# A change to a kernel

A Trainium2 kernel in raw Bass. Each change is traced through the code before it is run; then its result is given, and at the end why.

## The inputs

From the reference program:

~~~python
D_MODEL = 1024
BATCH = 1
SEQ = 2048
DEPTH = 2
DEC_BATCH = 1
DEC_SEQ = 64
PAST_LEN = 1024
CHUNK = 64
Q_BLOCK = 128
EPS = 1e-6
ROPE_BASE = 10000.0
MLA_HEADS = 8
QK_NOPE = 64
QK_ROPE = 32
V_HEAD = 64
Q_LORA = 384
KV_LORA = 256
M_HEADS = 4
M_DK = 64
M_DV = 128
G_HEADS = 8
G_DK = 128
G_DV = 128
CONV_W = 4
MIX_A = MLA_HEADS * V_HEAD + M_HEADS * M_DV
MIX_C = G_HEADS * G_DV
G_CONV_CH = 2 * G_HEADS * G_DK + G_HEADS * G_DV
IN_A_SIZES = (Q_LORA, KV_LORA, QK_ROPE, M_HEADS * M_DK, M_HEADS * M_DK, M_HEADS * M_DV,
              M_HEADS, M_HEADS, M_HEADS * M_DV, MIX_A)
IN_C_SIZES = (G_CONV_CH, G_HEADS, G_HEADS, MIX_C)
IN_A_DIM = sum(IN_A_SIZES)
IN_C_DIM = sum(IN_C_SIZES)
kernel_name = 'hybrid_mla_mlstm_gdn_stream_step'
~~~

The reference program's inputs, by name, type and shape:

~~~text
x_prompt: float32 [1, 2048, 1024]
x_sample: float32 [1, 64, 1024]
c_prompt: float32 [1, 1024]
c_sample: float32 [1, 1024]
cache_kv_latent: float32 [1, 1024, 256]
cache_k_rope: float32 [1, 1024, 32]
state_mlstm_C: float32 [1, 4, 64, 128]
state_mlstm_n: float32 [1, 4, 64]
state_mlstm_m: float32 [1, 4]
state_gdn_S: float32 [1, 8, 128, 128]
state_gdn_conv: float32 [1, 3, 3072]
a_w_ada: float32 [1024, 3072]
a_b_ada: float32 [3072]
a_g_norm: float32 [1024]
a_w_in: float32 [1024, 3240]
a_g_q_a: float32 [384]
a_w_q_b: float32 [384, 8, 96]
a_g_kv_a: float32 [256]
a_w_kv_b: float32 [256, 8, 128]
a_b_i: float32 [4]
a_b_f: float32 [4]
a_g_out: float32 [4, 128]
a_w_out: float32 [1024, 1024]
c_w_ada: float32 [1024, 3072]
c_b_ada: float32 [3072]
c_g_norm: float32 [1024]
c_w_in: float32 [1024, 4112]
c_w_conv: float32 [4, 3072]
c_a_log: float32 [8]
c_dt_bias: float32 [8]
c_g_out: float32 [128]
c_w_out: float32 [1024, 1024]
g_final: float32 [1024]
~~~

## The kernel

This version passes the check below. Parts that the changes do not touch are left out, as marked.

~~~python
from contextlib import ExitStack
import concourse.bass as bass
from concourse import mybir
F32 = mybir.dt.float32
ALU = mybir.AluOpType
ACT = mybir.ActivationFunctionType
AXX = mybir.AxisListType.X
P = 128
D = 1024
SEQ = 2048
DEC = 64
PAST = 1024
KD = D // P
NT = SEQ // P
NP = PAST // P
TS = NT
EPS = 1e-6
H, DN, DR, DV = 8, 64, 32, 64
DQ = DN + DR
QL, KVL = 384, 256
# ... lines 21 to 27 stand in the diff
CONST_NAMES = ["ident", "upto", "after", "neg", "diag", "ones"]
BATCHES = [[4 * k + j for j in range(4)] for k in range(NT // 4)] + [[TS]]
SOLVED = 2
def rows(t):
# ... lines 32 to 38 left out
    def link(self, ins):
        self.k += 1
        ins.then_inc(self.sem, 1)
        self.eng.wait_ge(self.sem, self.base + self.k)
# ... lines 43 to 52 left out
class Modulation:
    def __init__(self, nc, ctx, K, pre):
        self.nc, self.K = nc, K
        self.w = [ctx.enter_context(nc.sbuf_tensor(f"{pre}wada{j}", [P, KD, D], F32)) for j in range(2)]
        self.row = ctx.enter_context(nc.sbuf_tensor(pre + "mod_row", [2, 2 * D], F32))
# ... lines 58 to 60 left out
        self.w_in = [nc.alloc_semaphore(f"{pre}wada_in{j}") for j in range(2)]
        self.row_done, self.row_out, self.turned, self.own = (
            nc.alloc_semaphore(pre + n) for n in ("row_done", "row_out", "mod_turned", "mod_own"))
    def load(self, sp, w):
        for j in range(2):
            sp.dma_start(self.w[j][:, :, :], w[:, j * D:(j + 1) * D].rearrange("(k p) n -> p k n", p=P)).then_inc(self.w_in[j], 16)
    def rows(self, pe, j):
        nc = self.nc
        pe.wait_ge(self.w_in[j], 16)
# ... lines 70 to 84 left out
    def rows_out(self, dve, j):
        for q in (2 * j, 2 * j + 1):
            dve.wait_ge(self.row_done, q + 1)
            self.nc.vector.tensor_copy(self.row[:, q * 512:(q + 1) * 512], self.ps_row[q % 2][0:2, :]).then_inc(self.row_out, 1)
    def finish(self, dve):
        nc, K, ch, mt = self.nc, self.K, Chain(dve, self.own), self.mt
# ... lines 91 to 95 left out
        ch.link(nc.vector.tensor_tensor(K["scale"][:, 0, :, :], mt[:, 8:16, :],
                                        K["cols"][:, 40:48].unsqueeze(2).broadcast_to([P, 8, 2]), ALU.mult))
class Past:
    def __init__(self, nc, ctx, K):
        self.nc, self.K = nc, K
        def sb(name, shape):
            return ctx.enter_context(nc.sbuf_tensor("b_" + name, shape, F32))
# ... lines 103 to 107 left out
        self.kT = sb("kT", [DQ, H, PAST])
        self.v = sb("v", [P, NP, H * DV])
        self.pst, self.psv, self.psk = (ctx.enter_context(nc.psum_tensor(f"b_ps{i}", [P, 512], F32)) for i in range(3))
# ... lines 111 to 117 left out
    def store(self, sp, sc):
        for t in range(NP):
# ... lines 120 to 122 left out
            sp.dma_start(sc["pkT"][:, :, t * P:(t + 1) * P], self.kT[:, :, t * P:(t + 1) * P]).then_inc(self.st_k, 16)
        sp.wait_ge(self.st_v, 16 * NP)
        sp.wait_ge(self.st_k, 16 * NP)
    def tensor(self, pe, t):
        nc, ident = self.nc, self.K["consts"][:, 0, :]
        if t == 0:
            pe.wait_ge(self.w_in, 64)
# ... lines 130 to 135 left out
        nc.tensor.transpose(self.pst[:DR, 256:256 + P], self.kr[:, t, :], ident).then_inc(self.turned, 1)
# ... lines 137 to 148 left out
    def vector(self, dve, t):
        nc, kT, psk = self.nc, self.kT, self.psk
# ... lines 151 to 154 left out
        cols = slice(t * P, (t + 1) * P)
# ... lines 156 to 159 left out
        nc.vector.tensor_copy(kT[0:DN, 1:H:2, cols], o[DN:P]).then_inc(self.k_out, 1)
def setup(nc, io, sc, K):
    with ExitStack() as ctx:
        def sb(name, shape):
            return ctx.enter_context(nc.sbuf_tensor(name, shape, F32))
# ... lines 165 to 171 left out
        consts_in, vec_in, bcast_in, cols_done, cols_out, silu_t, silu_done, own, zeroed, zero_set, pad_stored = (
            nc.alloc_semaphore(f"p0_{n}") for n in
            ("consts_in", "vec_in", "bcast_in", "cols_done", "cols_out", "silu_t", "silu_done", "own", "zeroed",
             "zero_set", "pad_stored"))
        block = ctx.enter_context(nc.Block())
        @block.sync
        def _(sp):
            sp.dma_start(K["cs"][:, :, :], io["cos_sin"].rearrange("p (t c) -> p t c", c=DR)).then_inc(consts_in, 16)
# ... lines 180 to 200 left out
        def _(act):
# ... lines 202 to 209 left out
            nc.scalar.activation(tc[:, :], K["cols"][:, 0:16], ACT.Tanh, scale=0.5).then_inc(silu_t, 1)
# ... lines 211 to 214 left out
        def _(pe):
# ... lines 216 to 232 left out
        def _(dve):
            ch = Chain(dve, own)
            dve.wait_ge(cols_done, 2)
            nc.vector.tensor_copy(K["cols"][:, :], ps_vec[:, 0:83]).then_inc(cols_out, 1)
# ... lines 237 to 239 left out
            nc.vector.tensor_tensor(K["silu_c"][:, :], tc[:, :], K["cols"][:, 0:16], ALU.mult).then_inc(silu_done, 1)
# ... lines 241 to 251 left out
        def _(pool):
            nc.gpsimd.memset(K["mif"][:, :, :], 0.0).then_inc(zeroed, 1)
            nc.gpsimd.memset(K["abb"][:, :, :], 0.0).then_inc(zeroed, 1)
# ... lines 255 to 264 left out
def load_wkv(sp, io, wk, wv, loaded):
    w = io["a_w_kv_b"]
    for k in range(2):
        for dst, c0 in ((wk, 0), (wv, DN)):
            sp.dma_start(dst[:, k, :].rearrange("p (h d) -> p h d", d=DN),
                         w[k * P:(k + 1) * P, :, c0:c0 + DN]).then_inc(loaded, 16)
def project_a(nc, io, sc, K):
    with ExitStack() as ctx:
        def sb(name, shape):
            return ctx.enter_context(nc.sbuf_tensor("a_" + name, shape, F32))
        def sem(name):
            return nc.alloc_semaphore("a_" + name)
        w_in = sb("w_in", [P, KD, W_A])
# ... lines 278 to 280 left out
        x = [sb(f"x{u}", [P, D]) for u in range(2)]
        xn = sb("xn", [P, D])
        hT = [sb(f"hT{u}", [P, KD, P]) for u in range(2)]
        junk = sb("junk", [P, D])
        xs = sb("xs", [P, 3])
        ls = sb("ls", [P, 6])
        qa = sb("qa", [P, QL])
        ckr = sb("ckr", [P, KVL + DR])
# ... lines 289 to 293 left out
        kT = sb("kT", [DQ, H, P])
        v = sb("v", [P, H * DV])
        ym = sb("ym", [P, 1024])
        tz = sb("tz", [P, 3, 512])
        gt = sb("gt", [P, 1024])
        CA, CC = D // NT, 3 * D // NT
        w_ada = [sb(f"w_ada{u}", [P, KD, CA + CC]) for u in range(2)]
        b_ada = [sb(f"b_ada{u}", [2, CA + CC]) for u in range(2)]
# ... lines 302 to 309 stand in the diff
            sem(n) for n in ("x_squared", "x_mean", "x_rstd", "x_scaled", "xT_done", "hT_done"))
        lat_squared, lat_mean, lat_rstd, lat_scaled, latT_done, latT_out = (
            sem(n) for n in ("lat_squared", "lat_mean", "lat_rstd", "lat_scaled", "latT_done", "latT_out"))
        roped, krT_done, kT_out, z_tanh, gates_out = (
            sem(n) for n in ("roped", "krT_done", "kT_out", "z_tanh", "gates_out"))
        st_c, st_q, st_k, st_v, st_y, st_g, st_r = (sem("st_" + n) for n in "cqkvygr")
        filled = [sem(f"filled{b}") for b in range(4)]
# ... lines 317 to 323 stand in the diff
        ident = K["consts"][:, 0, :]
        block = ctx.enter_context(nc.Block())
        @block.sync
        def _(sp):
# ... lines 328 to 338 stand in the diff
                    sp.dma_start(w_ada[u][:, :, at:at + n], w[:, cols].rearrange("(k p) n -> p k n", p=P)).then_inc(ada_in[u], 16)
                    sp.dma_start(b_ada[u][:, at:at + n], b[cols].partition_broadcast(2)).then_inc(ada_in[u], 16)
            for u in range(2):
                load_ada(u, u)
            def store(t, u, i, nxt):
                n = rows(t)
                sp.wait_ge(lat_scaled, t + 1)
                out = io["p_kv"][bass.ds(t * P, P), :] if n == P else io["s_kv"]
                sp.dma_start(out, ckr[:n, 0:KVL]).then_inc(st_c, 16)
                b, c = slot("mv", t)
                sp.wait_ge(freed[b], c)
                sp.dma_start(sc["ym"][bass.ds(t * P, n), 0:S_G], ym[:n, :]).then_inc(st_y, 16)
                b, c = slot("v", t)
                sp.wait_ge(freed[b], c)
                sp.wait_ge(roped, t + 1)
                out = io["p_kr"][bass.ds(t * P, P), :] if n == P else io["s_kr"]
                sp.dma_start(out, qf[:n, H, DN:]).then_inc(st_r, 16)
                sp.dma_start(sc["v"][bass.ds(t * P, n), :], v[:n, :]).then_inc(st_v, 16)
                sp.wait_ge(gates_out, t + 1)
                sp.dma_start(sc["ym"][bass.ds(t * P, n), S_G:S_W], gt[:n, :]).then_inc(st_g, 16)
                if n == P:
                    b, c = slot("ada", t)
                    sp.wait_ge(freed[b], c)
                    sp.dma_start(sc["gate"][:, bass.ds(t * CA, CA)], b_ada[u][:, 0:CA]).then_inc(st_ada[u], 16)
                    sp.dma_start(sc["ada"][:, bass.ds(t * CC, CC)], b_ada[u][:, CA:]).then_inc(st_ada[u], 16)
# ... lines 364 to 372 left out
        def _(pool):
# ... lines 374 to 379 left out
            def body(t, u, i, nxt):
# ... lines 381 to 387 left out
                if not isinstance(t, int) or t < NT - 2:
                    pool.dma_start(x[u][:, :], io["x_prompt"][bass.ds((t + 2) * P, P), :]).then_inc(x_in[u], 16)
# ... lines 390 to 393 left out
        def _(pe):
            def turn_x(t):
                n = rows(t)
                pe.wait_ge(x_scaled, t + 1)
                for k in range(KD):
# ... lines 399 to 401 left out
            def claim(name, t):
                b, c = slot(name, t)
                if later(c - 1):
                    pe.wait_ge(freed[b], c - 1)
                return bank[b], filled[b]
            def proj(t, u, name, c0, w):
                n = rows(t)
                o, done = claim(name, t)
                for k in range(KD):
                    mm = nc.tensor.matmul(o[:n, 0:w], hT[u][:, k, :n], w_in[:, k, c0:c0 + w],
                                          start=(k == 0), stop=(k == KD - 1))
# ... lines 413 to 432 stand in the diff
                for k in range(3):
                    nc.tensor.transpose(psp[0][:, k * P:k * P + n], qa[:n, k * P:(k + 1) * P], ident[:n, :n])
                for k in range(2):
                    mm = nc.tensor.transpose(psp[1][:, k * P:k * P + n], ckr[:n, k * P:(k + 1) * P], ident[:n, :n])
                mm.then_inc(latT_done, 1)
                loaded(t, "gate0")
                proj(t, u, "mo", C_MO, 512)
                proj(t, u, "z0", C_Z, 512)
# ... lines 441 to 468 left out
                nc.tensor.transpose(psp[1][:DR, 256:256 + n], qf[:n, H, DN:], ident[:n, :n]).then_inc(krT_done, 1)
# ... lines 470 to 478 left out
        def _(act):
# ... lines 480 to 496 left out
            def take(name, t):
                b, c = slot(name, t)
                act.wait_ge(filled[b], c)
                return bank[b], freed[b]
            square_x(0, 0, 0)
            turned_x(0, 0)
            def body(t, u, i, nxt):
# ... lines 504 to 507 left out
                for name, src, width, col in (("qa", qa, QL, 0), ("ckr", ckr, KVL, 1)):
                    b, c = slot(name, t)
                    act.wait_ge(freed[b], c)
                    ins = nc.scalar.activation(junk[:n, 0:width], src[:n, 0:width], ACT.Square,
                                               scale=float(width) ** -0.5, accum_out=ls[:n, col:col + 1])
# ... lines 513 to 527 left out
                nc.scalar.activation(tz[:n, 0, :], o[:n, :], ACT.Tanh, scale=0.5).then_inc(free, 1)
                o, free = take("z0", t)
                nc.scalar.activation(tz[:n, 1, :], o[:n, :], ACT.Tanh, scale=0.5).then_inc(z_tanh, 1)
                for half in range(2):
                    o, free = take(f"q{half}", t)
                    nc.scalar.activation(qf[:n, half * 4:half * 4 + 4, :],
                                         o[:n, 0:384].rearrange("p (h d) -> p h d", d=DQ), ACT.Copy,
                                         scale=float(DQ) ** -0.5).then_inc(free, 1)
# ... lines 536 to 540 left out
                nc.scalar.activation(tz[:n, 2, :], o[:n, :], ACT.Tanh, scale=0.5).then_inc(z_tanh, 1)
# ... lines 542 to 549 left out
                act.wait_ge(freed[b], c)
                act.dma_start(sc["qT"][:, :, bass.ds(t * P, n)], qT[:, :, :n]).then_inc(st_q, 16)
                act.wait_ge(kT_out, t + 1)
                act.dma_start(sc["kT"][:, :, bass.ds(t * P, n)], kT[:, :, :n]).then_inc(st_k, 16)
            tile_rounds(act, body)
        @block.vector
        def _(dve):
            ch = Chain(dve, dve_own, 14)
            def scale_x(t, u):
                n = rows(t)
                dve.wait_ge(x_squared, t + 1)
                nc.vector.tensor_scalar(xs[:n, 1:2], xs[:n, 0:1], EPS, None, ALU.add).then_inc(x_mean, 1)
# ... lines 562 to 565 left out
            def take(name, t):
                b, c = slot(name, t)
                dve.wait_ge(filled[b], c)
                return bank[b], freed[b]
            scale_x(0, 0)
            def body(t, u, i, nxt):
                n = rows(t)
                ch.round(t)
                if nxt is not None:
                    scale_x(nxt, 1 - u)
                o, free = take("qa", t)
                nc.vector.tensor_copy(qa[:n, :], o[:n, 0:QL]).then_inc(free, 1)
# ... lines 578 to 583 stand in the diff
                dve.wait_ge(lat_rstd, t + 1)
# ... lines 585 to 593 stand in the diff
                                                    K["cols"][:, 48 + k:49 + k], None, ALU.mult))
                nc.vector.tensor_copy(cT[:, :, :n],
                                      psp[1][:, 0:256].rearrange("p (k n) -> p k n", n=P)[:, :, :n]).then_inc(latT_out, 1)
                b, c = slot("mo", t)
                dve.wait_ge(freed[b], c)
                dve.wait_ge(z_tanh, 2 * t + 1)
                if later(t):
                    dve.wait_ge(st_g, 16 * t)
                ch.link(nc.vector.tensor_scalar(tz[:n, 0:2, :], tz[:n, 0:2, :], 1.0, 0.5, ALU.add, ALU.mult))
                ch.link(nc.vector.tensor_tensor(tz[:n, 0, :], tz[:n, 0, :], K["g_mout"][:n, :], ALU.mult))
                o, free = take("z0", t)
                nc.vector.tensor_tensor(gt[:n, 0:512], tz[:n, 1, :], o[:n, :], ALU.mult).then_inc(free, 1)
# ... lines 606 to 609 left out
                ch.link(nc.vector.tensor_copy(qf[:n, H, DN:], ckr[:n, KVL:]))
                for half in range(2):
                    b, c = slot(f"q{half}", t)
                    dve.wait_ge(freed[b], c)
# ... lines 614 to 621 left out
                nc.vector.tensor_tensor(x2, rt[:n, 2], rt[:n, 3], ALU.add).then_inc(roped, 1)
# ... lines 623 to 627 left out
                nc.vector.tensor_copy(kT[0:DN, 1:H:2, :n], o[DN:P]).then_inc(free, 1)
                dve.wait_ge(z_tanh, 2 * (t + 1))
                ch.link(nc.vector.tensor_scalar(tz[:n, 2, :], tz[:n, 2, :], 1.0, 0.5, ALU.add, ALU.mult))
                o, free = take("z1", t)
                nc.vector.tensor_tensor(gt[:n, 512:], tz[:n, 2, :], o[:n, :], ALU.mult).then_inc(free, 1)
                b, c = slot("z1", t)
                dve.wait_ge(freed[b], c)
                nc.vector.tensor_tensor(gt[:n, 512:], gt[:n, 512:], tz[:n, 0, :], ALU.mult).then_inc(gates_out, 1)
                dve.wait_ge(krT_done, t + 1)
                nc.vector.tensor_copy(kT[DN:DQ, :, :n],
                                      psp[1][:DR, 256:256 + n].unsqueeze(1).broadcast_to([DR, H, n])).then_inc(kT_out, 1)
                if n == P:
                    o, free = take("ada", t)
                    dve.wait_ge(ada_in[u], 64 * (i + 1))
                    nc.vector.tensor_tensor(b_ada[u][:, :], o[0:2, 0:CA + CC], b_ada[u][:, :], ALU.add).then_inc(free, 1)
            tile_rounds(dve, body)
def attend(nc, io, sc, K):
    with ExitStack() as ctx:
        def sb(name, shape):
            return ctx.enter_context(nc.sbuf_tensor("c_" + name, shape, F32))
        def sem(name):
            return nc.alloc_semaphore("c_" + name)
        HALF = 8
        kT = sb("kT", [DQ, H, SEQ + DEC])
# ... lines 652 to 722 left out
        def width(t, j):
# ... lines 724 to 726 left out
        block = ctx.enter_context(nc.Block())
        @block.sync
        def _(sp):
# ... lines 730 to 735 left out
            def load_s_keys(h):
                sp.dma_start(kT[:, h, PAST:2 * PAST], sc["pkT"][:, h, :]).then_inc(s_keys_in[h], 16)
# ... lines 738 to 764 left out
        def _(pool):
# ... lines 766 to 795 left out
        def _(pe):
            def scores(s):
# ... lines 798 to 805 left out
                for i in range(pieces[t]):
                    if before_at[s, i]:
                        pe.wait_ge(expd, before_at[s, i])
                    c0, c1 = i * HALF * P, min((i + 1) * HALF * P, keys[t])
# ... lines 810 to 907 left out
        def _(act):
# ... lines 909 to 919 left out
            for s in STEPS:
                gates(s)
                mine = copies(s - 1, 1) if 1 <= s <= N else []
                for i in range(2):
                    if i < len(mine):
                        copy_turned(act, copy, s - 1, mine[i])
                    if s < N and i < pieces[head(s)[0]]:
# ... lines 927 to 932 left out
                        c0, c1 = i * HALF * P, min((i + 1) * HALF * P, keys[t])
# ... lines 934 to 945 left out
        def _(dve):
# ... lines 947 to 994 left out
            for s in STEPS:
                gates(s)
                if s < N:
                    t, h = head(s)
                    n = rows(t)
                    for i in range(pieces[t]):
                        dve.wait_ge(scored, piece_no[s, i])
                        c0, c1 = i * HALF * P, min((i + 1) * HALF * P, keys[t])
# ... lines 1003 to 1036 left out
def mlstm(nc, io, sc, K):
    with ExitStack() as ctx:
        def sb(name, shape):
            return ctx.enter_context(nc.sbuf_tensor("m_" + name, shape, F32))
        def sem(name):
            return nc.alloc_semaphore("m_" + name)
# ... lines 1043 to 1054 left out
        kT = sb("kT", [MK, MH, P])
# ... lines 1056 to 1063 left out
        bank = [ctx.enter_context(nc.psum_tensor(f"m_bank{i}", [P, 512], F32)) for i in range(8)]
        filled = [sem(f"filled{b}") for b in range(8)]
        freed = [sem(f"freed{b}") for b in range(8)]
        (w_in, own, e_ready, qw_ready, kw_ready, h_mean, h_rstd, h_ready, x1_ready, out_stored) = (
            sem(n) for n in ("w_in", "own", "e_ready", "qw_ready", "kw_ready", "h_mean", "h_rstd", "h_ready", "x1_ready",
                             "out_stored"))
# ... lines 1070 to 1095 left out
        def take(eng, name, t):
            done(eng, name, t)
            return bank[BANK[name]], freed[BANK[name]]
        def used(eng, name, t):
            eng.wait_ge(freed[BANK[name]], count[name, t])
        def by_head(ap, n, width=P):
# ... lines 1102 to 1104 left out
        block = ctx.enter_context(nc.Block())
        @block.sync
        def _(sp):
# ... lines 1108 to 1147 left out
        def _(pool):
# ... lines 1149 to 1153 left out
        def _(pe):
# ... lines 1155 to 1253 left out
        def _(act):
# ... lines 1255 to 1257 left out
            def turned(t):
# ... lines 1259 to 1262 left out
                split_heads(kT, o[:, 2 * P:], rows(t), MK ** -0.5).then_inc(free, 1)
# ... lines 1264 to 1292 left out
        def _(dve):
# ... lines 1294 to 1331 left out
            def heads(t):
# ... lines 1333 to 1348 left out
                nc.vector.tensor_scalar(ms[:n, 4:8], ms[:n, 0:4], 1.0 / MV, EPS, ALU.mult, ALU.add).then_inc(h_mean, 1)
# ... lines 1350 to 1357 left out
            def state(t):
# ... lines 1359 to 1362 left out
                for half, name in enumerate(("CA", "CB")):
                    o, free = take(dve, name, t)
                    nc.vector.tensor_tensor(C[s][:, 2 * half:2 * half + 2, :], C[s][:, 2 * half:2 * half + 2, :],
                                            o[0:MK, 0:2 * (MV + 1)].rearrange("p (h v) -> p h v", v=MV + 1), ALU.add).then_inc(free, 1)
# ... lines 1367 to 1370 left out
            for t in range(TILES):
# ... lines 1372 to 1380 left out
                if t == 1:
                    dve.wait_ge(w_in, 48)
# ... lines 1383 to 1387 left out
def project_c(nc, io, sc, K):
    with ExitStack() as ctx:
        def sb(name, shape):
            return ctx.enter_context(nc.sbuf_tensor("d_" + name, shape, F32))
        def sem(name):
# ... lines 1393 to 1398 stand in the diff
        xn = [sb(f"xn{u}", [P, D]) for u in range(2)]
        xs = sb("xs", [P, 3])
        hT = [sb(f"hT{u}", [P, KD, W]) for u in range(2)]
        past = [sb(f"past{s}", [P, 3, NB]) for s in range(2)]
        prow = sb("prow", [3 * NB, P])
        mrow = sb("mrow", [32, P])
        xb = [sb(f"xb{u}", [P, 3 + W]) for u in range(2)]
        cv = sb("cv", [P, W])
# ... lines 1407 to 1414 stand in the diff
        psc = ctx.enter_context(nc.psum_tensor("d_psc", [P, 512], F32))
        filled = [sem(f"filled{b}") for b in range(3)]
        freed = [sem(f"freed{b}") for b in range(3)]
# ... lines 1418 to 1423 left out
        (headed, tailed, convolved, tanhed, silu_done, z_tanh, own) = (
            sem(n) for n in ("headed", "tailed", "convolved", "tanhed", "silu_done", "z_tanh", "own"))
# ... lines 1426 to 1429 left out
        st_z = sem("st_z")
        ident = K["consts"][:, 0, :]
        parts = [(c, c + 4 * P) for c in range(0, GC, 4 * P)] + [(GC, W_C)]
        w_sem = [sem(f"w_in{j}") for j in range(len(parts))]
        ROUNDS = [[TS]] + [list(range(r, r + 4)) for r in range(0, NT, 4)]
        xtiles = [t for r in ROUNDS for t in r]
        class Item:
            def __init__(self, kind, r, a=0, b=0):
                self.kind, self.r, self.a, self.b = kind, r, a, b
                self.n = DEC if r == 0 else P
                self.tiles = len(ROUNDS[r]) if r is not None else 0
                self.w = self.n * self.tiles
        work, late = [Item("norm", 0), Item("norm", 1, 0), Item("x", 0)], []
        def put_block(r, b):
            turn = Item("turn", r, b)
            turn.block = Item("block", r, b)
            work.append(turn.block)
            late.append(turn)
            while len(late) > (2 if r <= 1 else 1):
                work.append(late.pop(0))
        for j in range(4):
            if j < 3:
                work.append(Item("norm", 1, j + 1))
            put_block(0, j)
            work.append(Item("x", 1, j))
# ... lines 1455 to 1462 stand in the diff
                    put_block(0, b + 4)
                starts, ends = (range(19, 23), range(20, 24)) if r == 1 else (range(3, 19, 5), range(5, 21, 5))
                if r + 1 < len(ROUNDS) and b in ends:
                    work.append(Item("x", r + 1, ends.index(b)))
                if r + 1 < len(ROUNDS) and b in starts:
                    work.append(Item("norm", r + 1, starts.index(b)))
                if b % 2 == 1 and (r > 1 or b > 8):
                    work.append(rest.pop(0))
                if r == 1 and b == 22:
                    work.append(Item("tails", 0))
            if r == 1 or r == len(ROUNDS) - 1:
                work += rest
                rest = []
        work += late + [Item("tails", len(ROUNDS) - 1)]
        blocks = [w for w in work if w.kind == "block"]
        turns = [w for w in work if w.kind == "turn"]
# ... lines 1479 to 1485 stand in the diff
        for k, w in enumerate(banked):
            w.bank, w.held = k % 3, k // 3 + 1
        wide = [w for w in turns if w.a < 2 * GH]
# ... lines 1489 to 1493 left out
        rounds_x = {r: sum(len(ROUNDS[y]) for y in range(r + 1)) for r in range(len(ROUNDS))}
        block = ctx.enter_context(nc.Block())
# ... lines 1496 to 1502 left out
        def _(sp):
            sp.dma_start(prow[:, :], io["state_gdn_conv"].rearrange("j (b p) -> (j b) p", p=P)).then_inc(past_in, 16)
            for s in range(2):
                sp.dma_start(mrow[16 * s:16 * s + 16, :], sc["ada"][s, 0:2 * D].rearrange("(b p) -> b p", p=P)).then_inc(past_in, 16)
# ... lines 1507 to 1509 left out
                sp.wait_ge(x_scaled, k - AHEAD + 1)
                load_x(sp, k)
            for w in work:
# ... lines 1513 to 1519 stand in the diff
                if w.a < 2 * GH:
                    u = w.k % 2
                    sp.wait_ge(silu_done, w.k + 1)
# ... lines 1523 to 1533 left out
            sp.wait_ge(st_z, 16 * len(zs))
        @block.gpsimd
        def _(pool):
            nc.gpsimd.memset(past[PROMPT][:, :, :], 0.0).then_inc(past_zero, 1)
            pool.wait_ge(past_zero, 1)
            for w in work:
                if w.kind == "norm":
# ... lines 1541 to 1546 left out
                elif w.kind == "block":
# ... lines 1548 to 1554 left out
                    pool.wait_ge(freed[w.bank], w.held)
# ... lines 1556 to 1558 left out
        @block.tensor
        def _(pe):
            pe.wait_ge(past_in, 48)
            nc.tensor.transpose(psc[:, 128:160], mrow[:, :], ident[0:32, 0:32])
# ... lines 1563 to 1569 stand in the diff
                        pe.wait_ge(freed[w.bank], w.held - 1)
                    o = bank[w.bank]
                if w.kind == "x":
                    pe.wait_ge(x_scaled, w.k + 1)
                    for k in range(KD):
# ... lines 1575 to 1579 left out
                elif w.kind == "block":
                    if w.a == 0:
                        pe.wait_ge(hT_done, 2 * rounds_x[w.r])
                    for k in range(KD):
# ... lines 1584 to 1594 stand in the diff
                        u = w.v % 2
                        pe.wait_ge(silu_done, w.k + 1)
                        if w.v >= 2:
                            pe.wait_ge(turned_out[u], w.v // 2)
# ... lines 1599 to 1601 left out
                elif w.kind == "tails":
# ... lines 1603 to 1609 left out
        def _(act):
            last = len(parts) - 1
            def load_w(*which):
                for j in which:
                    c0, c1 = parts[j]
                    act.dma_start(w_in[:, :, c0:c1], io["c_w_in"][:, c0:c1].rearrange("(k p) n -> p k n", p=P)).then_inc(w_sem[j], 16)
# ... lines 1616 to 1620 left out
            for w in work:
# ... lines 1622 to 1633 left out
                elif w.kind == "x":
# ... lines 1635 to 1637 left out
                    for k in range(KD):
                        if k % 4 == 0:
                            act.wait_ge(xT_done, 2 * w.k + 1 + k // 4)
                        ins = nc.scalar.activation(hT[w.r % 2][:, k, w.a * P:w.a * P + n], pst[k // 4][:, k % 4, :n],
                                                   ACT.Identity, bias=K["shift"][:, 1, k, s:s + 1],
                                                   scale=K["scale"][:, 1, k, s:s + 1])
                        if k % 4 == 3:
                            ins.then_inc(hT_done, 1)
                elif w.kind == "block":
                    u = w.k % 2
                    act.wait_ge(filled[w.bank], w.held)
# ... lines 1649 to 1651 left out
                    nc.scalar.activation(xb[u][:, 3:3 + w.w], bank[w.bank][:, 0:w.w], ACT.Copy).then_inc(freed[w.bank], 1)
                    act.wait_ge(convolved, w.k + 1)
                    act.wait_ge(tailed, w.k + 1)
                    nc.scalar.activation(xb[u][:, 3:3 + w.w], cv[:, 0:w.w], ACT.Tanh).then_inc(tanhed, 1)
                elif w.kind == "z":
                    act.wait_ge(filled[w.bank], w.held)
# ... lines 1658 to 1664 stand in the diff
                    if w.a < 2 * GH:
                        for j in range(w.tiles):
                            t = ROUNDS[w.r][j]
                            ch.link(nc.scalar.activation(junk[:n, :], tok[u][:n, j, :], ACT.Square, accum_out=K["ss"][:n, t, w.a - GH:w.a - GH + 1]))
# ... lines 1669 to 1671 left out
                elif w.kind == "tails":
# ... lines 1673 to 1682 left out
        def _(dve):
# ... lines 1684 to 1688 left out
            nc.vector.scalar_tensor_tensor(K["scale"][:, 1, :, :], mt[:, 8:16, :], 1.0,
                                           K["cols"][:, 75:83].unsqueeze(2).broadcast_to([P, 8, 2]), ALU.add, ALU.mult).then_inc(mod_set, 1)
            nc.vector.tensor_copy(past[SAMPLE][:, :, :], psc[:, 0:3 * NB].rearrange("p (j b) -> p j b", b=NB)).then_inc(past_set, 1)
            dve.wait_ge(wconv_half, 1)
            for w in work:
                n = w.n
                if w.kind == "norm":
                    dve.wait_ge(x_squared, w.k + 1)
                    nc.vector.tensor_scalar(xs[:n, 1:2], xs[:n, 0:1], EPS, None, ALU.add).then_inc(x_mean, 1)
                    dve.wait_ge(x_rstd, w.k + 1)
                    nc.vector.tensor_scalar(xn[w.k % 2][:n, :], x[w.k % AHEAD][:n, :], xs[:n, 2:3], None, ALU.mult).then_inc(x_scaled, 1)
                elif w.kind == "block":
# ... lines 1701 to 1704 left out
                    dve.wait_ge(freed[w.bank], w.held)
                    tap = [K["wconv"][:, j * NB + w.a:j * NB + w.a + 1] for j in range(CW)]
                    ch.link(nc.vector.tensor_scalar(cv[:, 0:w.w], xb[u][:, 0:w.w], tap[0], None, ALU.mult))
                    for j in range(1, CW):
                        ins = nc.vector.scalar_tensor_tensor(cv[:, 0:w.w], xb[u][:, j:j + w.w], tap[j],
                                                             cv[:, 0:w.w], ALU.mult, ALU.add)
# ... lines 1711 to 1717 left out
                            dve.wait_ge(turned[last.v % 2], last.v // 2 + 1)
                        if last.a < 2 * GH:
                            dve.wait_ge(st_s[u], 16 * last.stored)
# ... lines 1721 to 1735 stand in the diff
        self.nc, self.pre, self.batches = nc, pre, batches
        flat = self.SQ * self.SQ + self.SQ
        def sb(name, shape):
            return ctx.enter_context(nc.sbuf_tensor(pre + name, shape, F32))
# ... lines 1740 to 1745 left out
        self.own, self.T_ready, self.TT_ready, self.st_T, self.st_TT = (
            nc.alloc_semaphore(pre + n) for n in ("solve_own", "T_ready", "TT_ready", "st_T", "st_TT"))
# ... lines 1748 to 1773 left out
        self.ch = Chain(dve, self.own)
# ... lines 1775 to 1832 left out
def local(nc, io, sc, K):
    with ExitStack() as ctx:
        def sb(name, shape):
            return ctx.enter_context(nc.sbuf_tensor("l_" + name, shape, F32))
        def sem(name):
            return nc.alloc_semaphore("l_" + name)
        GR = range(2)
        TILES = NT + 1
        LOADS = 3
        kT, qT = ([sb(f"{n}{v}", [P, GH, P]) for v in range(LOADS)] for n in ("kT", "qT"))
# ... lines 1843 to 1850 left out
        bank = [ctx.enter_context(nc.psum_tensor(f"l_bank{i}", [P, 512], F32)) for i in range(8)]
        filled = [sem(f"filled{b}") for b in range(8)]
        freed = [sem(f"freed{b}") for b in range(8)]
        par_d, par_a, own, decayed, masked, squared, next_in, cleared = (
            sem(n) for n in ("par_d", "par_a", "own", "decayed", "masked", "squared", "next_in", "cleared"))
        kT_in, qT_in = ([sem(f"{n}_in{v}") for v in range(LOADS)] for n in ("kT", "qT"))
# ... lines 1857 to 1863 left out
        use = {key: k for k, key in enumerate(order)}
        def claim(pe, name, i):
            k = use[name, i]
            if k >= 8:
                pe.wait_ge(freed[k % 8], k // 8)
            return bank[k % 8], filled[k % 8]
        def done(eng, name, i):
            k = use[name, i]
            eng.wait_ge(filled[k % 8], k // 8 + 1)
        def take(eng, name, i):
            done(eng, name, i)
            return bank[use[name, i] % 8], freed[use[name, i] % 8]
        def used(eng, name, i):
            k = use[name, i]
            eng.wait_ge(freed[k % 8], k // 8 + 1)
# ... lines 1879 to 1884 left out
        block = ctx.enter_context(nc.Block())
        @block.sync
        def _(sp):
# ... lines 1888 to 1941 left out
        def _(pe):
# ... lines 1943 to 1981 left out
        def _(act):
# ... lines 1983 to 2021 left out
        def _(pool):
# ... lines 2023 to 2031 left out
        def _(dve):
            ch = Chain(dve, own)
            NTH = [P, NT + 1, GH]
            ch.link(nc.vector.tensor_tensor(u16[:, :, 0:GH], K["abb"][:, :, 0:GH], K["dt_b"].unsqueeze(1).broadcast_to(NTH), ALU.add))
            ch.link(nc.vector.tensor_scalar(u16[:, :, GH:], K["abb"][:, :, GH:], -1.0, None, ALU.mult))
# ... lines 2037 to 2045 left out
            o, _ = take(dve, "sums", 0)
# ... lines 2047 to 2077 left out
def recur(nc, io, sc, K):
    with ExitStack() as ctx:
        def sb(name, shape):
            return ctx.enter_context(nc.sbuf_tensor("r_" + name, shape, F32))
        def sem(name):
            return nc.alloc_semaphore("r_" + name)
# ... lines 2084 to 2087 left out
        kT, TT, Tc, nA = K["n_kT"], K["n_TT"], K["n_Tc"], K["n_nA"]
# ... lines 2089 to 2091 left out
        S = [sb("S0", [P, GH, P]), K["S_sample"]]
# ... lines 2093 to 2103 left out
        bank = [ctx.enter_context(nc.psum_tensor(f"r_bank{i}", [P, 512], F32)) for i in range(8)]
        filled = [sem(f"filled{b}") for b in range(8)]
        freed = [sem(f"freed{b}") for b in range(8)]
        kT_in, qT_in, lv_in, aT_in, kv_in, z_in, x_in = (
            [sem(f"{n}_in{u}") for u in range(2)] for n in ("kT", "qT", "lv", "aT", "kv", "z", "x"))
# ... lines 2109 to 2136 left out
        def take(eng, name, t):
            done(eng, name, t)
            return bank[BANK[name]], freed[BANK[name]]
# ... lines 2140 to 2160 left out
        block = ctx.enter_context(nc.Block())
        @block.sync
        def _(sp):
# ... lines 2164 to 2229 left out
        def _(pe):
# ... lines 2231 to 2344 left out
        def _(act):
# ... lines 2346 to 2407 left out
        def _(pool):
# ... lines 2409 to 2448 left out
        def _(dve):
# ... lines 2450 to 2538 left out
        io[name] = io[name][0]
# ... lines 2540 to 2543 left out
        sc = {"ym": scratch("ym", (T, S_W)), "v": scratch("v", (T, H * DV)), "kT": scratch("kT", (DQ, H, T)),
              "qT": scratch("qT", (DQ, H, T)), "pv": scratch("pv", (PAST, H * DV)),
              "pkT": scratch("pkT", (DQ, H, PAST)), "x1": scratch("x1", (T, D)),
              "mix": scratch("mix", (T, D)), "qkv": scratch("qkv", (SEQ + P, GC)), "z": scratch("z", (T, D)), "gate": scratch("gate", (2, D)), "ada": scratch("ada", (2, 3 * D)),
              "g_T": scratch("g_T", ((NT + 1) * 32, 1024)), "g_TTd": scratch("g_TTd", ((NT + 1) * 32, 1024))}
# ... lines 2549 to 2551 left out
        K = {}
# ... lines 2553 to 2599 left out
def kernel(**inputs):
# ... lines 2601 to 2604 left out
    arrays, io = {}, {}
    consts, cs = shape_tables()
    for name, a in [(n, inputs[n]) for n in INPUTS] + [("consts", consts), ("cos_sin", cs)]:
        a = _np.ascontiguousarray(a)
        arrays[f"in_{name}"] = a
        io[name] = nc.dram_tensor(f"in_{name}", a.shape, mybir.dt.from_np(a.dtype), kind="ExternalInput").ap()
    for name, shape in OUTPUTS:
        io[name] = nc.dram_tensor(f"out_{name}", shape, F32, kind="ExternalOutput").ap()
# ... lines 2613 to 2615 left out
~~~

## The check

Each version is built for the chip and then run in the instruction-level simulator with its race detector on. The run must end, and the outputs must be finite and agree with the reference within bounds. A version can fail by a data race, a semaphore race, a deadlock, NaN or inf, wrong values, a read of memory that it has not written, or a refusal by the build. The simulator fills memory that was never written with NaN and refuses most reads of bytes that still belong to an earlier tile. The race detector takes semaphore waits and drains, with what follows from them, as order. Queue order serves between TensorE's matmuls and transposes, except in the row-tile case below; on another engine it does not order a compute instruction's write after an earlier compute instruction's read, whatever the distance. It also counts as data races, when nothing orders them, two engines on one PSUM bank and 32-partition quadrant, reads included; two matmuls from different row tiles of one tiling mode into one bank and quadrant; and two Pool instructions in which different Q7 cores both read or both write the same 16 partitions, the cores being counted from each operand's start partition. A wait on an engine's compute instruction covers its earlier compute instructions. Most reads of SBUF or PSUM bytes last written under another tensor's name are refused, padding included.

## Change 1, to the kernel above

~~~diff
--- before.py
+++ after.py
@@ -21,7 +21,8 @@
 MH, MK, MV = 4, 64, 128
 GH, GD, GC = 8, 128, 3072
 CW = 4
-C_Q, C_KV, C_MQ, C_MV, C_G, C_MO, C_Z, W_A = 0, 384, 672, 1184, 1696, 1704, 2216, 3240
+C_Q, C_KV, C_G, C_MQ, C_MV, C_MO, C_Z, W_A = 0, 384, 672, 680, 1192, 1704, 2216, 3240
+D_MQ, D_G = 672, 1696
 W_C = GC + 2 * GH + GH * GD
 S_MQ, S_MK, S_MV, S_G, S_W = 0, 256, 512, 1024, 2048
 PROMPT, SAMPLE = 0, 1
@@ -302,8 +303,9 @@
         pst = [ctx.enter_context(nc.psum_tensor(f"a_pst{i}", [P, 4, P], F32)) for i in range(2)]
         psp = [ctx.enter_context(nc.psum_tensor(f"a_psp{i}", [P, 512], F32)) for i in range(2)]
         bank = [ctx.enter_context(nc.psum_tensor(f"a_bank{i}", [P, 512], F32)) for i in range(4)]
-        PARTS = {"latent": (C_Q, C_MQ), "mlstm": (C_MQ, C_MO), "gate0": (C_MO, C_Z + 512), "gate1": (C_Z + 512, W_A)}
+        PARTS = {"latent": (C_Q, C_G), "mlstm": (C_MQ, C_MO), "gate0": (C_MO, C_Z + 512), "gate1": (C_Z + 512, W_A)}
         part_in = {name: sem(f"{name}_in") for name in PARTS}
+        part_dmas = {name: 32 if name == "latent" else 16 for name in PARTS}
         weights_in = sem("weights_in")
         x_in = [sem(f"x_in{u}") for u in range(2)]
         x_squared, x_mean, x_rstd, x_scaled, xT_done, hT_done = (
@@ -317,7 +319,7 @@
         freed = [sem(f"freed{b}") for b in range(4)]
         act_own, dve_own = sem("act_own"), sem("dve_own")
         ada_in, st_ada = ([sem(f"{n}{u}") for u in range(2)] for n in ("ada_in", "st_ada"))
-        SLOTS = ["qa", "ckr", "mqk", "mv", "gif", "mo", "z0", "q0", "q1", "v", "kT", "z1", "qT0", "qT1", "ada"]
+        SLOTS = ["qa", "ckr", "mqk", "mv", "mo", "z0", "q0", "q1", "v", "kT", "z1", "qT0", "qT1", "ada"]
         def slot(name, t):
             s = SLOTS.index(name)
             return s % 4, t * (len(SLOTS[s % 4::4])) + s // 4 + 1
@@ -328,11 +330,15 @@
             names = list(PARTS)
             for name, (c0, c1) in PARTS.items():
                 if name in names[2:]:
-                    sp.wait_ge(part_in[names[names.index(name) - 2]], 16)
+                    sp.wait_ge(part_in[names[names.index(name) - 2]], part_dmas[names[names.index(name) - 2]])
                 if name == "gate1":
                     sp.dma_start(wq[:, :, :], io["a_w_q_b"].rearrange("(k p) h d -> p k (h d)", p=P)).then_inc(weights_in, 16)
                     load_wkv(sp, io, wk, wv, weights_in)
-                sp.dma_start(w_in[:, :, c0:c1], io["a_w_in"][:, c0:c1].rearrange("(k p) n -> p k n", p=P)).then_inc(part_in[name], 16)
+                s0 = D_MQ if name == "mlstm" else c0
+                sp.dma_start(w_in[:, :, c0:c1], io["a_w_in"][:, s0:s0 + c1 - c0].rearrange("(k p) n -> p k n", p=P)).then_inc(part_in[name], 16)
+                if name == "latent":
+                    sp.dma_start(w_in[:, :, C_G:C_G + 8],
+                                 io["a_w_in"][:, D_G:D_G + 8].rearrange("(k p) n -> p k n", p=P)).then_inc(part_in[name], 16)
             def load_ada(t, u):
                 for w, b, c0, at, n in ((io["a_w_ada"], io["a_b_ada"], 2 * D, 0, CA), (io["c_w_ada"], io["c_b_ada"], 0, CA, CC)):
                     cols = bass.ds(c0 + t * n, n)
@@ -413,20 +419,19 @@
                 mm.then_inc(done, 1)
             def loaded(t, name):
                 if isinstance(t, int) and t == 0:
-                    pe.wait_ge(part_in[name], 16)
+                    pe.wait_ge(part_in[name], part_dmas[name])
             turn_x(0)
             def body(t, u, i, nxt):
                 n = rows(t)
                 pe.wait_ge(hT_done, 2 * (t + 1))
                 loaded(t, "latent")
                 proj(t, u, "qa", C_Q, QL)
-                proj(t, u, "ckr", C_KV, KVL + DR)
+                proj(t, u, "ckr", C_KV, KVL + DR + 8)
                 if nxt is not None:
                     turn_x(nxt)
                 loaded(t, "mlstm")
                 proj(t, u, "mqk", C_MQ, 512)
                 proj(t, u, "mv", C_MV, 512)
-                proj(t, u, "gif", C_G, 8)
                 pe.wait_ge(lat_scaled, t + 1)
                 if later(t):
                     pe.wait_ge(kT_out, t)
@@ -578,6 +583,8 @@
                 o, free = take("ckr", t)
                 if later(t):
                     dve.wait_ge(st_c, 16 * t)
+                nc.vector.tensor_tensor(K["mif"][:n, bass.ds(t, 1), :].rearrange("p a g -> p (a g)"),
+                                        o[:n, KVL + DR:KVL + DR + 8], K["b_if"][:n, :], ALU.add)
                 nc.vector.tensor_copy(ckr[:n, :], o[:n, 0:KVL + DR]).then_inc(free, 1)
                 dve.wait_ge(lat_squared, t + 1)
                 nc.vector.tensor_scalar(ls[:n, 2:4], ls[:n, 0:2], EPS, None, ALU.add).then_inc(lat_mean, 1)
@@ -585,9 +592,6 @@
                 ch.link(nc.vector.tensor_scalar(qa[:n, :], qa[:n, :], ls[:n, 4:5], None, ALU.mult))
                 nc.vector.scalar_tensor_tensor(ckr[:n, 0:KVL], ckr[:n, 0:KVL], ls[:n, 5:6], K["g_kv"][:n, :],
                                                ALU.mult, ALU.mult).then_inc(lat_scaled, 1)
-                o, free = take("gif", t)
-                nc.vector.tensor_tensor(K["mif"][:n, bass.ds(t, 1), :].rearrange("p a g -> p (a g)"),
-                                        o[:n, 0:8], K["b_if"][:n, :], ALU.add).then_inc(free, 1)
                 dve.wait_ge(latT_done, t + 1)
                 for k in range(3):
                     ch.link(nc.vector.tensor_scalar(qaT[:, k, :n], psp[0][:, k * P:k * P + n],
@@ -1393,6 +1397,8 @@
             return nc.alloc_semaphore("d_" + name)
         NB = GC // P
         W = 4 * P
+        AB = 2 * GH
+        THIRDS = [(0, 352), (352, 696), (696, AB + D)]
         w_in = sb("w_in", [P, KD, W_C])
         AHEAD, FEW = 3, 5
         x = [sb(f"x{u}", [P, D]) for u in range(AHEAD)]
@@ -1407,8 +1413,8 @@
         sl = [sb(f"sl{u}", [P, W]) for u in range(2)]
         junk = sb("junk", [P, P])
         ts = [sb(f"ts{u}", [P, 4, P]) for u in range(2)]
-        tz = sb("tz", [P, 512])
-        zo = sb("zo", [P, 512])
+        tz = sb("tz", [P, 352])
+        zo = sb("zo", [P, 352])
         pst = [ctx.enter_context(nc.psum_tensor(f"d_pst{i}", [P, 4, P], F32)) for i in range(2)]
         bank = [ctx.enter_context(nc.psum_tensor(f"d_bank{i}", [P, 512], F32)) for i in range(3)]
         tok = [ctx.enter_context(nc.psum_tensor(f"d_tok{i}", [P, 4, P], F32)) for i in range(2)]
@@ -1455,8 +1461,7 @@
         rest = []
         for r in range(1, len(ROUNDS)):
             for q in (0, 1) if r == 1 else (r,):
-                rest += [Item("z", q, j, half) for j in range(len(ROUNDS[q])) for half in range(2)] + \
-                        [Item("ab", q, j) for j in range(len(ROUNDS[q]))]
+                rest += [Item("z", q, j, third) for j in range(len(ROUNDS[q])) for third in range(3)]
             for b in range(NB):
                 put_block(r, b)
                 if r == 1 and b + 4 < NB:
@@ -1479,7 +1484,11 @@
         xs_items = [w for w in work if w.kind == "x"]
         norms = [w for w in work if w.kind == "norm"]
         zs = [w for w in work if w.kind == "z"]
-        banked = [w for w in work if w.kind in ("block", "z", "ab")]
+        banked = [w for w in work if w.kind in ("block", "z")]
+        def gate_columns(w):
+            c0, c1 = THIRDS[w.b]
+            skip = AB if w.b == 0 else 0
+            return skip, slice(c0 + skip - AB, c1 - AB), c1 - c0 - skip
         for group in (blocks, turns, xs_items, norms, zs):
             for k, w in enumerate(group):
                 w.k = k
@@ -1513,7 +1522,8 @@
                 if w.kind == "z":
                     row = ROUNDS[w.r][w.a] * P
                     sp.wait_ge(freed[w.bank], w.held)
-                    sp.dma_start(sc["z"][row:row + w.n, w.b * 512:(w.b + 1) * 512], zo[:w.n, :]).then_inc(st_z, 16)
+                    _, cols, m = gate_columns(w)
+                    sp.dma_start(sc["z"][row:row + w.n, cols], zo[:w.n, 0:m]).then_inc(st_z, 16)
                 if w.kind != "turn":
                     continue
                 t0 = ROUNDS[w.r][0]
@@ -1563,7 +1573,7 @@
             nc.tensor.transpose(psc[:, 0:3 * NB], prow[:, :], ident[0:3 * NB, 0:3 * NB]).then_inc(pastT, 1)
             for w in work:
                 n = w.n
-                if w.kind in ("block", "z", "ab"):
+                if w.kind in ("block", "z"):
                     if w.r == 0:
                         pe.wait_ge(w_sem[w.a // 4 if w.kind == "block" else -1], 16)
                     if w.held > 1:
@@ -1584,11 +1594,11 @@
                         mm = nc.tensor.matmul(o[:, 0:w.w], w_in[:, k, w.a * P:(w.a + 1) * P], hT[w.r % 2][:, k, 0:w.w],
                                               start=(k == 0), stop=(k == KD - 1))
                     mm.then_inc(filled[w.bank], 1)
-                elif w.kind in ("z", "ab"):
-                    c0, width = (GC + 16 + w.b * 512, 512) if w.kind == "z" else (GC, 16)
+                elif w.kind == "z":
+                    c0, c1 = THIRDS[w.b]
                     for k in range(KD):
-                        mm = nc.tensor.matmul(o[:n, 0:width], hT[w.r % 2][:, k, w.a * P:w.a * P + n],
-                                              w_in[:, k, c0:c0 + width], start=(k == 0), stop=(k == KD - 1))
+                        mm = nc.tensor.matmul(o[:n, 0:c1 - c0], hT[w.r % 2][:, k, w.a * P:w.a * P + n],
+                                              w_in[:, k, GC + c0:GC + c1], start=(k == 0), stop=(k == KD - 1))
                     mm.then_inc(filled[w.bank], 1)
                 elif w.kind == "turn":
                     if w.a >= GH:
@@ -1658,7 +1668,8 @@
                     if w.k >= 1:
                         z = zs[w.k - 1]
                         act.wait_ge(freed[z.bank], z.held)
-                    nc.scalar.activation(tz[:n, :], bank[w.bank][:n, :], ACT.Tanh, scale=0.5).then_inc(z_tanh, 1)
+                    skip, _, m = gate_columns(w)
+                    nc.scalar.activation(tz[:n, 0:m], bank[w.bank][:n, skip:skip + m], ACT.Tanh, scale=0.5).then_inc(z_tanh, 1)
                 elif w.kind == "turn" and w.a >= GH:
                     u = w.v % 2
                     act.wait_ge(turned[u], w.v // 2 + 1)
@@ -1721,15 +1732,15 @@
                     nc.vector.scalar_tensor_tensor(sl[u][:, 0:w.w], xb[u][:, 3:3 + w.w], 1.0, cv[:, 0:w.w],
                                                    ALU.add, ALU.mult).then_inc(silu_done, 1)
                 elif w.kind == "z":
+                    skip, _, m = gate_columns(w)
                     dve.wait_ge(z_tanh, w.k + 1)
-                    ch.link(nc.vector.tensor_scalar(tz[:n, :], tz[:n, :], 1.0, 0.5, ALU.add, ALU.mult))
+                    if w.b == 0:
+                        nc.vector.tensor_copy(K["abb"][:n, ROUNDS[w.r][w.a], :], bank[w.bank][:n, 0:AB])
+                    ch.link(nc.vector.tensor_scalar(tz[:n, 0:m], tz[:n, 0:m], 1.0, 0.5, ALU.add, ALU.mult))
                     if w.k >= 1:
                         dve.wait_ge(st_z, 16 * w.k)
-                    nc.vector.tensor_tensor(zo[:n, :], bank[w.bank][:n, :], tz[:n, :], ALU.mult).then_inc(freed[w.bank], 1)
-                elif w.kind == "ab":
-                    dve.wait_ge(filled[w.bank], w.held)
-                    t = ROUNDS[w.r][w.a]
-                    nc.vector.tensor_copy(K["abb"][:n, t, :], bank[w.bank][:n, 0:16]).then_inc(freed[w.bank], 1)
+                    nc.vector.tensor_tensor(zo[:n, 0:m], bank[w.bank][:n, skip:skip + m], tz[:n, 0:m],
+                                            ALU.mult).then_inc(freed[w.bank], 1)
 class Solver:
     SQ, NB = 32, 4
     def __init__(self, nc, ctx, pre, batches, bufs):
~~~

### Trace

1. The hunks, in order.
- Constants: `C_G` moves to 672, `C_MQ` to 680, `C_MV` to 1192; `D_MQ`, `D_G` are new DRAM offsets.
- `PARTS`/`part_dmas`: latent is now (0,672), mlstm (680,1704); latent counts 32.
- `SLOTS` loses "gif": 14 names over four banks.
- SP weight load: source offset `s0`, an extra 8-column DMA, waits through `part_dmas`.
- PE: `loaded` uses `part_dmas`, "ckr" is 296 wide, the gif projection is gone.
- DVE: the `mif` add moves before the `ckr` copy; the gif take is gone.
- project_c: `AB`, `THIRDS`; `tz`, `zo` shrink to 352; z items come in thirds; `ab` items vanish; `gate_columns`; SP, PE, ACT and DVE arms follow.

2. Columns of the first weight. The sizes 384, 256, 32, 256, 256, 512, 4, 4, 512, 1024 give DRAM starts 672 for mlstm q, 1184 for v, 1696 for the gates, 1704 for mo, 2216 for z. Latent loads 0:672 to 0:672. The extra DMA loads 1696:1704 to 672:680. Mlstm has `s0`=672 and length 1024, so 672:1696 lands in 680:1704, with v at 680+512=1192=`C_MV`. gate0 and gate1 keep c0. Every column 0:3240 is written once, and the two latent destinations are disjoint.

3. Can a latent wait pass early? Two DMAs add 16 each to `part_in["latent"]`. PE waits for 32 and SP, before gate0, waits for `part_dmas`["latent"]=32. No printed wait asks 16 of it, so no partial mixture satisfies a wait. gate1 waits 16 on mlstm, which has one DMA. The Trainium skill's DMA page says that only the full count means the data landed; 32 is the full count of both.

4. The ckr projection. `C_KV`=384 with width 256+32+8=296 covers w_in 384:680, the gates being the last 8. It takes 296 fp32, under the 512 of one bank. DVE reads 288:296 for `mif` and 0:288 for `ckr`. The add has one PSUM input and `K["b_if"]` in SBUF, legal for VectorE. It follows `take("ckr")`, hence `filled`. It carries no increment, but the next DVE instruction increments `freed`, and a wait on that covers the add, so PE's reuse of the bank is ordered after both reads. The add writes only `mif`, so no DVE neighbour depends on it.

5. Slots with 14 names: bank 0 has qa, mo, v, qT1; bank 1 ckr, z0, kT, ada; bank 2 mqk, q0, z1; bank 3 mv, q1, qT0. At t=0 mo is bank 0 count 2 and waits freed[0]>=1, which is qa. At t=5 ckr is bank 1 count 21 and waits 20, ada of t=4. At t=5 mqk has count 16 and waits 15, z1 of t=4. At t=16 ada is skipped (n=64); its count 68 is the last on bank 1, and no later claim needs it. Each claim waits for the preceding free, so the increments of one `freed` are serial though engines differ.

6. Is there a new cycle? Within a tile, mo now waits for qa, z0 for ckr, q0 for mqk, q1 for mv: each consumer used to be required at the same claim or earlier in the sequence. The pairs mo→v, z0→kT, q0→z1, q1→qT0, v→qT1, kT→ada are as before. Across tiles, qa(t+1) waits for qT1(t) and ckr(t+1) for ada(t). DVE's ada ends body t and needs only PE's ada(t) and `ada_in`; nothing there needs PE work of t+1. No cycle appears.

7. Did a lost wait guard something? Does ACT's write of `tz[:,0]` at mo(t) still follow DVE's last read of it at t-1? mo(t) is filled after freed[0] from qa(t), a DVE instruction of body t behind the `gates_out` product of t-1; PE also waits `lat_scaled` t+1. Closed. Does overwriting hT[1-u] still follow PE(t-1)? `turn_x(nxt)` is queued on PE after ckr(t), and its `xT_done` covers earlier PE reads. `psp` is guarded by `lat_scaled` and `kT_out`. gif's free after `lat_scaled` gave PE nothing that its own `lat_scaled` wait lacks.

8. `Chain(dve, dve_own, 14)` has a fixed base per round. The gif add was never a link and the moved add is none either, so 14 stays right.

9. project_c thirds: widths 352, 344, 344. `gate_columns` gives b=0: skip 16, columns 0:336, m=336; b=1: 336:680, m=344; b=2: 680:1024, m=344. They cover 1024 exactly. PE reads w_in GC+0:352, GC+352:696, GC+696:1040, and W_C-GC=1040. `tz` and `zo` at 352 hold m.

10. Item counts: round 0 had 2+1=3 per tile, now 3; round 1 had 8+4=12, now 12. `rest` has 15 at r=1: eight pops (b=9..23), then seven flushed. r=2..4: 12 items, 12 pops at odd b. Positions and bank rotation are unchanged. Round 0's three items come at b=9,11,13, before x(2) rewrites hT[0] at b=20; that rewrite waits `xT_done`, which follows them on PE.

11. One z item, k=0: PE waits `w_sem[-1]` for the last part, which contains the AB columns, and fills the bank. ACT reads 16:352 into `tz`. DVE waits z_tanh>=1, copies 0:16 to `abb`, scales `tz` by a link, multiplies and frees. Do ACT and DVE meet in the bank? The `abb` copy stands after the `z_tanh` wait, so ACT has finished. The free on the product covers the copy. For k=25 ACT waits z 24's free before rewriting `tz`, and DVE waits st_z>=400 before rewriting `zo`, so stores are serial. The end value is 16*51=816, and SP's wait uses len(zs).

12. Could the extra z items deadlock? ACT z(k) needs DVE z(k-1), which needs SP's store z(k-2). SP walks the same `work` order and its printed turn waits concern earlier blocks, so dependencies point backwards. `abb` row t is written on :n only, the rest comes from the setup memset, and the readers are in later blocks.

13. Weighing: no fault was found. The riskiest access is DVE's `abb` copy from a bank ACT also reads, closed by `dve.wait_ge(z_tanh, w.k + 1)`; next is the unsignalled `mif` add, closed by the `freed` increment of the copy behind it. Some unprinted waits remain in the bodies, but those that the changed slots touch are looked up by name. The forecast is a pass.

Verdict before the run: it passes the check (chance of passing: 90 in 100).

### Result

The version passed the check. It also gave the right result on a Trainium2 chip.

## Why change 1 passed

A near version failed with a data race:

~~~text
PsumBankConflict: PSUM bank conflict (core 0): DVE READ(d_bank0) and the earlier Activation READ(d_bank0) both use PSUM bank 2, partitions 0-31, and nothing orders them: the earlier instruction is Activation instruction #1127 and engine DVE is only synchronized with Activation instructions through #1124.
Prior Instruction I-15256 : ACT Activation wait:S[d_filled0]>=9 out=[dt.float32@d_tz_set:[[352, 64], [1, 336]]] in=[dt.float32@d_bank0_set+16:[[512, 64], [1, 336]], 0, 0.5, 0] func=ActivationFunctionType.Tanh  update:S[d_z_tanh]++1
[cut]
~~~

From that version to this one:

~~~diff
--- before.py
+++ after.py
@@ -1734,8 +1734,7 @@
                 elif w.kind == "z":
                     skip, _, m = gate_columns(w)
+                    dve.wait_ge(z_tanh, w.k + 1)
                     if w.b == 0:
-                        dve.wait_ge(filled[w.bank], w.held)
                         nc.vector.tensor_copy(K["abb"][:n, ROUNDS[w.r][w.a], :], bank[w.bank][:n, 0:AB])
-                    dve.wait_ge(z_tanh, w.k + 1)
                     ch.link(nc.vector.tensor_scalar(tz[:n, 0:m], tz[:n, 0:m], 1.0, 0.5, ALU.add, ALU.mult))
                     if w.k >= 1:
~~~

The easiest place to break is DVE's new small copy out of the z bank. The first of each tile's three z items now carries the 16 `AB` columns. ACT reads columns 16:352 of that bank for the Tanh, and DVE reads 0:16 for `K["abb"]`. The columns are disjoint, but both engines read the same PSUM bank on the same partitions.

In this version `dve.wait_ge(z_tanh, w.k + 1)` stands above the `if w.b == 0:` copy. ACT's Tanh is the instruction that raises `z_tanh`, so its bank read is finished before DVE's copy starts. The later product increments `freed[w.bank]`, and a wait on it also covers the copy.

The near version put only `dve.wait_ge(filled[w.bank], w.held)` before the copy and the `z_tanh` wait after it. ACT's Tanh waits on the same semaphore (`wait:S[d_filled0]>=9`), so the two readers were released together. The message names a DVE READ of `d_bank0` against Activation #1127, with DVE synchronized only through #1124. It does not print the DVE instruction, but the diff moves only the waits around this copy, and the product stands behind the `z_tanh` wait in both versions, so the read is the copy.

The check's statement gives the rule: two engines on one PSUM bank and quadrant conflict, reads included. The Trainium skill's PSUM page reports the same for ScalarE and VectorE reads on the chip. The near version on a chip: not run.

The trace in hindsight. The forecast was right. Step 11 decided it: it asked whether ACT and DVE meet in the bank and closed the question with the `z_tanh` wait, exactly the line whose later position failed in the near version. 

Recounted: z widths 352, 344 and 344 sum to 1040; 17 tiles by 3 give 51 z items and 16*51 = 816; `rest` holds 15 items at r=1, with eight pops and seven flushed.

Step 13 rested partly on left-out lines: "Some unprinted waits remain in the bodies, but those that the changed slots touch are looked up by name." Step 8 also could not count the links in the unprinted lines. The pass settles these doubts for the simulated run, and the chip run separately gave the right result.

To carry over. When a small extra read of a PSUM bank is folded into an item that another engine also reads, check that one of the two reads waits for the other's completion (here the new read waits for that engine's) and not just for the matmul's `filled`; disjoint columns and read-only access do not remove the conflict.
